# A change to a kernel

A Trainium2 kernel in raw Bass. Each change is traced through the code before it is run; then its result is given, and at the end why.

## The inputs

From the reference program:

~~~python
D_MODEL = 1024
BATCH = 1
SEQ = 256
DEPTH = 2
GRID_W = 64
CTX_LEN = 256
HEAD_DIM = 64
ROPE_PAIRS_PER_AXIS = HEAD_DIM // 4
ROPE_THETA = 10000.0
EPS = 1e-6
Q_BLOCK = 128
NA_HEADS = 8
WIN_ROWS = 8
WIN_COLS = 16
GQA_HEADS = 8
GQA_KV_HEADS = 2
NA_W = NA_HEADS * HEAD_DIM
GQA_Q_W = GQA_HEADS * HEAD_DIM
GQA_KV_W = GQA_KV_HEADS * HEAD_DIM
AB_SPLITS = [NA_W, 2 * NA_W, 3 * NA_W, 3 * NA_W + GQA_Q_W, 3 * NA_W + GQA_Q_W + GQA_KV_W]
AB_IN = 3 * NA_W + GQA_Q_W + 2 * GQA_KV_W
AB_OUT = NA_W + GQA_Q_W
DIFF_HEADS = D_MODEL // (2 * HEAD_DIM)
DIFF_W = DIFF_HEADS * 2 * HEAD_DIM
DIFF_IN = 3 * DIFF_W
N_EXPERTS = 64
TOP_K = 8
D_EXPERT = D_MODEL // 4
ROUTED_SCALE = 2.5
MOE_BLOCK = 128
N_EVEN = (DEPTH + 1) // 2
N_ODD = DEPTH // 2
kernel_name = 'hybrid_na_gqa_diffattn_moe_dit'
_drawn_inputs = setup_inputs
def setup_inputs(seed: int = 0) -> dict:
    key = jax.random.key(seed)
    keys = jax.random.split(key, 29)
    D, E, F = D_MODEL, N_EXPERTS, D_EXPERT
    def normal(i, shape, scale):
        return jax.random.normal(keys[i], shape, jnp.float32) * scale
    def gain(i, shape):
        return 1.0 + normal(i, shape, 0.05)
    return {
        'x': normal(0, (BATCH, SEQ, D), 1.0),
        'c': normal(1, (BATCH, D), 1.0),
        'ctx': normal(2, (BATCH, CTX_LEN, D), 1.0),
        'c_ctx': normal(3, (D,), 1.0),
        'ada_w': normal(4, (DEPTH, D, 6 * D), 0.5 * D ** -0.5),
        'ada_b': normal(5, (DEPTH, 6 * D), 0.02),
        'norm_mix': gain(6, (DEPTH, D)),
        'norm_ffn': gain(7, (DEPTH, D)),
        'ab_w_in': normal(8, (N_EVEN, D, AB_IN), D ** -0.5),
        'ab_w_out': normal(9, (N_EVEN, AB_OUT, D), AB_OUT ** -0.5),
        'na_rpb': normal(10, (N_EVEN, NA_HEADS, 2 * WIN_ROWS - 1, 2 * WIN_COLS - 1), 0.05),
        'gqa_q_gain': gain(11, (N_EVEN, HEAD_DIM)),
        'gqa_k_gain': gain(12, (N_EVEN, HEAD_DIM)),
        'diff_w_in': normal(13, (N_ODD, D, DIFF_IN), D ** -0.5),
        'diff_w_out': normal(14, (N_ODD, DIFF_W, D), DIFF_W ** -0.5),
        'diff_lq1': normal(15, (N_ODD, HEAD_DIM), 0.1),
        'diff_lk1': normal(16, (N_ODD, HEAD_DIM), 0.1),
        'diff_lq2': normal(17, (N_ODD, HEAD_DIM), 0.1),
        'diff_lk2': normal(18, (N_ODD, HEAD_DIM), 0.1),
        'diff_sub_gain': gain(19, (N_ODD, 2 * HEAD_DIM)),
        'router_w': normal(20, (DEPTH, D, E), D ** -0.5),
        'router_bias': normal(21, (DEPTH, E), 0.01),
        'expert_w_gate': normal(22, (DEPTH, E, D, F), D ** -0.5),
        'expert_w_up': normal(23, (DEPTH, E, D, F), D ** -0.5),
        'expert_w_down': normal(24, (DEPTH, E, F, D), F ** -0.5),
        'shared_w_gate': normal(25, (DEPTH, D, F), D ** -0.5),
        'shared_w_up': normal(26, (DEPTH, D, F), D ** -0.5),
        'shared_w_down': normal(27, (DEPTH, F, D), F ** -0.5),
        'final_norm': gain(28, (D,)),
    }
def setup_inputs(seed=0):
    import zlib
    import numpy as np
    out = dict(_drawn_inputs(seed))
    spreads = {}
    factors = {'na_rpb': 8.0,
     'gqa_q_gain': 5.254,
     'gqa_k_gain': 6.732,
     'diff_lk1': 2.781,
     'diff_lk2': 3.674,
     'diff_sub_gain': 3.006}
    for name, (base, spread) in spreads.items():
        noise = np.random.default_rng([zlib.crc32(name.encode()), seed]).standard_normal(out[name].shape)
        drawn = base * np.exp(spread * noise) if base else spread * noise
        out[name] = jnp.asarray(drawn.astype(out[name].dtype))
    for name, factor in factors.items():
        out[name] = (out[name] * factor).astype(out[name].dtype)
    return out
~~~

## The kernel

This version passes the check below. Parts that the changes do not touch are left out, as marked.

~~~python
from contextlib import ExitStack
import numpy as np
import concourse.bass as bass
from concourse import mybir
F32 = mybir.dt.float32
BF16 = mybir.dt.bfloat16
I32 = mybir.dt.int32
ALU = mybir.AluOpType
ACT = mybir.ActivationFunctionType
AX = mybir.AxisListType.X
P = 128
D = 1024
KD = D // P
CTX = 256
LAT = 256
GRID_W = 64
WIN_COLS = 16
WIN_ROWS = 8
HEAD = 64
# ... lines 20 to 23 left out
DIFF_HEADS = 8
EPS = 1e-6
SCALE = HEAD ** -0.5
E = 64
# ... lines 28 to 32 left out
STREAMS = 2
TILES = (CTX + LAT) // P
SLOTS = 128
BIG = 16384
MASKED = -1e30
# ... lines 38 to 55 left out
    for half in range(2):
# ... lines 57 to 74 left out
    row, column = (t // GRID_W).astype(np.float32), (t % GRID_W).astype(np.float32)
# ... lines 76 to 83 left out
class Stage:
    def __init__(self, nc, name):
        self.nc, self.name, self.sems, self.stack = nc, name, [], ExitStack()
    def __enter__(self):
        return self
    def sb(self, name, shape, dt=F32):
        return self.stack.enter_context(self.nc.sbuf_tensor(f"{self.name}_{name}", shape, dt))
    def sem(self, name):
        s = self.stack.enter_context(self.nc.semaphore(f"{self.name}_{name}"))
        self.sems.append(s)
        return s
# ... lines 95 to 100 left out
                def _(sp):
                    for s in self.sems:
                        sp.sem_clear(s)
        self.stack.close()
class Chain:
    def __init__(self, eng, sem):
        self.eng, self.sem, self.n = eng, sem, 0
    def __call__(self, ins):
        self.n += 1
        ins.then_inc(self.sem, 1)
        self.eng.wait_ge(self.sem, self.n)
BLOCK = 512
STREAM = 4
AB_FIRST = 3
class Stream:
# ... lines 116 to 131 left out
    def feed(self, sp, upto, first, used=None):
        for n in range(self.fed, upto):
            if n - STREAM >= first:
                sp.wait_ge(*used(n - STREAM - first))
            src = self.blocks[n]
            sp.dma_start(self.at(n)[:, :, 0:src.shape[-1]], src).then_inc(self.loaded[n % STREAM], 16)
        self.fed = max(self.fed, upto)
    def at(self, n):
        return self.wb[:, n % STREAM, :].rearrange("p (k n) -> p k n", n=BLOCK)
    def take(self, pe, n):
        pe.wait_ge(self.loaded[n % STREAM], 16 * (n // STREAM + 1))
        return self.at(n)
class Core:
    def __init__(self, nc, ctx, a):
        def sb(name, shape, dt=F32):
            return ctx.enter_context(nc.sbuf_tensor(name, shape, dt))
# ... lines 148 to 151 left out
        self.mod = sb("mod", [P, 2, 6 * KD, STREAMS])
        self.amp = sb("amp", [P, 2, 2, STREAMS, KD])
        self.hT = sb("hT", [P, KD, TILES * P])
        self.silu = sb("silu", [P, KD, 32])
        self.wb = sb("wb", [P, STREAM, KD * BLOCK])
# ... lines 157 to 162 stand in the diff
        flat = self.pool[:, i:i + n].rearrange("p i c -> p (i c)")
        return flat.rearrange("p (t c) -> p t c", c=512 if n == 1 else D)
    def gate_column(self, layer, which, stream, k):
        return self.mod[:, layer, (2 + 3 * which) * KD + k, stream:stream + 1]
    def shift_column(self, layer, which, stream, k):
        return self.mod[:, layer, 3 * which * KD + k, stream:stream + 1]
class Modulation:
    def __init__(self, core, st, jobs, first, sum_banks, col_banks):
        self.core, self.jobs, self.first = core, jobs, first
        self.sum_banks, self.col_banks = sum_banks, col_banks
        self.part = st.sb("part", [P, 2, BLOCK])
        self.sums_ready, self.part_ready = st.sem("sums_ready"), st.sem("part_ready")
        self.colsum_ready, self.col_done = st.sem("colsum_ready"), st.sem("col_done")
# ... lines 176 to 178 left out
        core, nc = self.core, self.core.nc
# ... lines 180 to 182 left out
        bank = self.sum_banks[n % len(self.sum_banks)]
# ... lines 184 to 189 left out
        core, nc = self.core, self.core.nc
# ... lines 191 to 193 left out
        bank = self.col_banks[n % len(self.col_banks)]
# ... lines 195 to 202 left out
        bank = self.sum_banks[n % len(self.sum_banks)]
# ... lines 204 to 206 left out
        layer, block = self.jobs[n]
# ... lines 208 to 210 left out
    def dve_finish(self, dve, link):
        core, nc = self.core, self.core.nc
        dve.wait_ge(self.col_done, len(self.jobs))
        per = BLOCK // P
        for layer in sorted({l for l, _ in self.jobs}):
# ... lines 216 to 220 left out
            for which in range(2):
                at = (3 * which + 1) * KD
                if not lo <= at < hi:
                    continue
                gain = core.cols[:, 12 * KD + 16 * which + KD * layer:][:, 0:KD]
                for s in range(STREAMS):
# ... lines 227 to 232 stand in the diff
    nc = core.nc
    with Stage(nc, "adaln") as st:
# ... lines 235 to 241 stand in the diff
            @block.sync
            def _(sp):
                sp.dma_start(cond[:, 0, :], a["c_ctx"].rearrange("(p k) -> p k", k=KD)).then_inc(cond_in, 16)
# ... lines 245 to 265 stand in the diff
                for n in range(MOD_FIRST):
                    m.pe_sums(pe, n)
                    if n == 0:
                        pe.wait_ge(const_in, 16)
# ... lines 270 to 272 left out
                pe.wait_ge(rows_in, 48)
                nc.tensor.transpose(core.ps[:, 6, 0:P], rows[:], core.c("ident")).then_inc(rowsT, 1)
            @block.vector
            def _(dve):
# ... lines 277 to 280 left out
                link(nc.vector.reciprocal(tmp[:, 0, :], tmp[:, 1, :]))
                nc.vector.tensor_tensor(core.silu[:, :, 0:STREAMS].rearrange("p k s -> p s k"), cond[:],
                                        tmp[:, 0, :].rearrange("p (s k) -> p s k", s=STREAMS),
                                        ALU.mult).then_inc(silu_ready, 1)
                for n in range(MOD_FIRST):
# ... lines 286 to 324 stand in the diff
                    core.amp[:, layer, which, s, k:k + 1], core.shift_column(layer, which, s, k))
        with nc.Block() as block:
            @block.sync
            def _(sp):
                if sync:
# ... lines 330 to 336 stand in the diff
                    nc.scalar.activation(out, src, ACT.Identity, scale=amp, bias=shift).then_inc(taken[1], 1)
# ... lines 338 to 344 stand in the diff
                        mm = nc.tensor.transpose(core.ps[:, n % 8, j * P:(j + 1) * P],
                                                 xn[:, 2 * i + j, k * P:(k + 1) * P], core.c("ident"))
# ... lines 347 to 354 stand in the diff
                    nc.vector.tensor_scalar(out, src, amp, shift, ALU.mult, ALU.add).then_inc(taken[0], 1)
def rotate(nc, link, pairs, tmp, cos, sin):
# ... lines 357 to 367 left out
class QKNorm:
    ITEMS = [("q", c) for c in range(4)] + [("k", g) for g in range(GQA_KV)]
    def __init__(self, core, st, a, w):
        self.core, self.a, self.w = core, a, w
        self.gain = st.sb("gain", [P, 2, HEAD])
        self.sq = st.sb("sq", [P, TILES, GQA_HEADS * HEAD])
        self.ss = st.sb("ss", [P, 4, TILES * GQA_HEADS])
# ... lines 375 to 377 left out
        self.gains_in, self.own = st.sem("gains_in"), st.sem("own")
        self.var_ready, self.root_ready = st.sem("var_ready"), st.sem("root_ready")
        self.qk_ready, self.turned = st.sem("qk_ready"), st.sem("turned")
        self.taken = [st.sem("taken_dve"), st.sem("taken_act")]
# ... lines 382 to 384 left out
    def act_root(self, act):
        nc = self.core.nc
        act.wait_ge(self.var_ready, 1)
        nc.scalar.activation(self.ss[:, 2, :], self.ss[:, 1, :], ACT.Sqrt)
        nc.scalar.activation(self.sk[:, 2, :], self.sk[:, 1, :], ACT.Sqrt).then_inc(self.root_ready, 1)
# ... lines 390 to 401 left out
        core, nc = self.core, self.core.nc
        gain, sq, ss, sk, tmp, kdup = self.gain, self.sq, self.ss, self.sk, self.tmp, self.kdup
        q, k = self.w.qb, self.w.kvb[:, :, 0:GQA_KV * HEAD]
        link = Chain(dve, self.own)
# ... lines 406 to 443 left out
                mm = nc.tensor.transpose(self.core.ps[:, n, t * P:(t + 1) * P], src, self.core.c("ident"))
# ... lines 445 to 453 left out
        summed, taken = st.sem("summed"), st.sem("taken")
        blocks = [3, 4, 0, 1, 2]
        items = [(b, j) for b in blocks for j in range(4)]
# ... lines 457 to 463 left out
            def _(sp):
                qk.load(sp)
                core.stream.feed(sp, core.stream.end["ab_w_in_rest"] + STREAM, first, lambda b: (summed, 4 * b + 4))
# ... lines 467 to 501 left out
            def _(dve):
                dve.wait_ge(taken, 8)
                qk.dve_norm(dve)
                qk.dve_take(dve)
            @block.scalar
            def _(act):
                for n, (b, j) in enumerate(items):
                    if n == 8:
                        qk.act_root(act)
                    act.wait_ge(summed, n + 1)
                    nc.scalar.activation(target(b, j), core.ps[:, n % 8, 0:widths[b]], ACT.Copy,
                                         scale=SCALE if b == 0 else 1.0).then_inc(taken, 1)
                qk.act_take(act)
def attend_even(core, w):
    nc = core.nc
    with Stage(nc, "attn0") as st:
# ... lines 518 to 524 left out
        turned, pT_ready, summed, out_done = st.sem("turned"), st.sem("pT_ready"), st.sem("summed"), st.sem("out_done")
        own, rest_own = st.sem("own"), st.sem("rest_own")
        items = [(h, s, i) for h in range(HEADS) for s in range(STREAMS) for i in range(2)]
# ... lines 528 to 548 left out
        with nc.Block() as block:
            @block.sync
            def _(sp):
                core.stream.feed(sp, core.stream.end["ab_w_out"], rest.first, rest.used)
# ... lines 553 to 636 left out
            def _(act):
# ... lines 638 to 651 left out
                for n in range(N):
                    nk = keys(items[n][1])
                    act.wait_ge(max_ready, n + 1)
                    nc.scalar.activation(p[:, n % 4, 0:nk], core.ps[:, n % 2, 0:nk], ACT.Exp, bias=mx[:, n % 4, 1:2],
                                         accum_out=mx[:, n % 4, 2:3]).then_inc(exp_ready, 1)
# ... lines 657 to 663 left out
            def _(pool):
                for n in (n for n in range(len(items)) if n % 3 != 2):
                    nk = keys(items[n][1])
                    pool.wait_ge(recip_ready, n + 1)
                    if n >= 4:
                        pool.wait_ge(turned, n - 3)
                    nc.gpsimd.tensor_scalar(pn[:, n % 4, 0:nk], p[:, n % 4, 0:nk], mx[:, n % 4, 3:4], None,
                                            ALU.mult).then_inc(norm_pool, 1)
def project_out(core, a, layer, which_w, w, tiles, oT_at):
    nc = core.nc
    streams = sorted({t // 2 for t in tiles})
    with Stage(nc, f"out{layer}") as st:
        diag = st.sb("diag", [P, len(streams), KD, P])
        grow = st.sb("grow", [P, len(streams), D])
        prod = st.sb("prod", [P, 2, 512])
# ... lines 679 to 685 stand in the diff
                for i, s in enumerate(streams):
                    pe.wait_ge(diag_ready, i + 1)
                    for half in range(2):
                        for k in range(4):
                            mm = nc.tensor.matmul(core.ps[:, 6 + half, k * P:(k + 1) * P], core.c("ones"),
# ... lines 691 to 697 stand in the diff
                    for k in range(KD):
                        mm = nc.tensor.matmul(core.ps[:, n % 6, :], core.hT[:, k, oT_at(t)], wo[:, k, :],
                                              start=k == 0, stop=k == KD - 1)
                    mm.then_inc(summed, 1)
            @block.vector
            def _(dve):
                for i, s in enumerate(streams):
                    for k in range(KD):
                        ins = nc.vector.tensor_scalar(diag[:, i, k, :], core.c("ident"),
                                                      core.gate_column(layer, 0, s, k), None, ALU.mult)
                    ins.then_inc(diag_ready, 1)
                for i, s in enumerate(streams):
# ... lines 710 to 716 stand in the diff
                    nc.vector.tensor_tensor(prod[:, n % 2, :], core.ps[:, n % 6, :],
                                            grow[:, streams.index(t // 2), cols], ALU.mult).then_inc(own, 1)
# ... lines 719 to 724 stand in the diff
        def sb(name, shape):
            return stack.enter_context(nc.sbuf_tensor(name, shape, F32))
        self.qaT, self.kaT, self.va, self.qb, self.qbT = (core.piece(i) for i in range(5))
        self.kvb = sb("kvb", [P, TILES, 2 * GQA_KV * HEAD])
        self.kbT = sb("kbT", [P, GQA_KV, 512])
        self.bias = sb("na_bias", [P, NA_HEADS, REL, GRID_W])
        self.rpb_rows = nc.dram_tensor("rpb_rows", (NA_HEADS * (2 * WIN_ROWS - 1), P), F32, kind="Internal").ap()
# ... lines 732 to 740 left out
def route(core, a, r, sw, layer, tiles):
# ... lines 742 to 744 left out
    with Stage(nc, f"route{layer}") as st:
# ... lines 746 to 758 left out
        turned, taken, rows_out = st.sem("turned"), [st.sem("taken_dve"), st.sem("taken_act")], st.sem("rows_out")
        gu_ready, silu_ready, hid_ready = st.sem("gu_ready"), st.sem("silu_ready"), st.sem("hid_ready")
        hidT_turned, hidT_ready, down_ready = st.sem("hidT_turned"), st.sem("hidT_ready"), st.sem("down_ready")
        down_taken, own, parts_ready = st.sem("down_taken"), st.sem("own"), st.sem("parts_ready")
        gu_bank = lambda i: (4, 1)[i % 2]
        back = [(i, half) for i in range(NT) for half in range(2)]
        with nc.Block() as block:
            @block.sync
            def _(sp):
                r.load_first_experts(sp)
                for i in range(NT):
                    sp.wait_ge(taken[0], i + 1)
                    sp.wait_ge(taken[1], i + 1)
                    sp.dma_start(r.h_rows[i * P:(i + 1) * P, :], hrow[:, i, :]).then_inc(rows_out, 16)
                sp.wait_ge(rows_out, 16 * NT)
            @block.tensor
            def _(pe):
                def h(k, i):
                    return core.hT[:, k, (t0 + i) * P:(t0 + i + 1) * P]
                pe.wait_ge(rw_in, 16)
                for i in range(NT):
                    for k in range(KD):
# ... lines 781 to 793 stand in the diff
                        pe.wait_ge(taken[0], NT)
                    if i >= 2:
# ... lines 796 to 824 left out
                mm.then_inc(placed, 1)
                for j in range(NT):
# ... lines 827 to 832 stand in the diff
                down(NS - 1)
            @block.scalar
            def _(act):
# ... lines 836 to 838 left out
                for i in range(NT):
                    act.wait_ge(turned, 2 * i + 2)
                    nc.scalar.copy(hrow[:, i, 512:D], core.ps[:, 2, :]).then_inc(taken[1], 1)
# ... lines 842 to 909 left out
class SharedWeights:
    def __init__(self, core, stack, a, layer):
        nc = core.nc
        def sb(name, shape):
            return stack.enter_context(nc.sbuf_tensor(f"{name}{layer}", shape, F32))
        self.a, self.layer = a, layer
        self.rw, self.bias = sb("rw", [P, KD, E]), sb("rbias", [P, E])
        self.wgu, self.wd = sb("sh_wgu", [P, KD, 2, F]), sb("sh_wd", [P, KF, D])
        self.rw_in, self.bias_in, self.wgu_in, self.wd_in = (
            nc.alloc_semaphore(f"{n}{layer}") for n in ("rw_in", "bias_in", "wgu_in", "wd_in"))
# ... lines 920 to 926 left out
class Routing:
    def __init__(self, core, stack, a, layer, NT):
        nc = core.nc
        def sb(name, shape, dt=F32):
            return stack.enter_context(nc.sbuf_tensor(f"{name}{layer}", shape, dt))
# ... lines 932 to 947 left out
RING = 4
GROUP = 8
GROUPS = E // GROUP
def experts(core, a, r, sw, layer, tiles):
    nc = core.nc
    NT = len(tiles)
# ... lines 954 to 1096 left out
                mm = nc.tensor.transpose(core.ps[:, 6, k * P:(k + 1) * P], hid[:, s % 2, k:F:KF], core.c("ident"))
# ... lines 1098 to 1138 left out
                mm = nc.tensor.transpose(core.ps[:, 6, k * P:(k + 1) * P], hid[:, j, k * P:(k + 1) * P], core.c("ident"))
# ... lines 1140 to 1255 left out
            def _(sp):
                sp_pass(sp, 0, True)
                further(sp, lambda base, b: sp_pass(sp, base, False))
            @block.gpsimd
            def _(pool):
                last_row, last_out = pool.to_reg(T - 1), pool.to_reg(T * TOP_K - 1)
                bounds[:] = [last_row, last_out]
                nc.gpsimd.memset(xs[:], 0.0).then_inc(cleared, 1)
                pool.wait_ge(cleared, 1)
                pool_pass(pool, 0, True)
                further(pool, lambda base, b: pool_pass(pool, base, False))
                for i in range(2):
                    pool.wait_ge(scattered[i], 16 * (E // 2))
            @block.scalar
            def _(act):
                act_pass(act, 0, True)
                further(act, lambda base, b: act_pass(act, base, False))
            @block.vector
            def _(dve):
                dve_pass(dve, 0, True, 0)
                further(dve, lambda base, b: dve_pass(dve, base, False, b))
            @block.tensor
            def _(pe):
                pe_pass(pe, 0, True)
                further(pe, lambda base, b: pe_pass(pe, base, False))
def combine(core, r, layer, tiles):
    nc = core.nc
    streams = sorted({t // 2 for t in tiles})
    with Stage(nc, f"combine{layer}") as st:
# ... lines 1285 to 1290 stand in the diff
        y_view = r.y_rows.rearrange("(t p k) d -> t p k d", p=P, k=TOP_K)
        with nc.Block() as block:
            @block.sync
            def _(sp):
                for i in range(len(tiles)):
                    if i >= 2:
                        sp.wait_ge(summed, i - 1)
                    sp.dma_start(yr[:, i % 2], y_view[i]).then_inc(y_in[i % 2], 16)
# ... lines 1299 to 1309 left out
            def _(pool):
                link = Chain(pool, pool_own)
                for i in range(len(tiles)):
                    pool.wait_ge(y_in[i % 2], 16 * (i // 2 + 1))
                    v = yr[:, i % 2]
                    link(nc.gpsimd.tensor_tensor(v[:, 0], v[:, 0], v[:, 1], ALU.add))
                    nc.gpsimd.tensor_tensor(v[:, 0], v[:, 0], v[:, 2], ALU.add).then_inc(pool_summed, 1)
            @block.vector
            def _(dve):
                link = Chain(dve, own)
                for i, s in enumerate(streams):
                    if i >= 1:
                        dve.wait_ge(spread, i)
                    for k in range(KD):
                        ins = nc.vector.tensor_scalar(diag[:, k, :], core.c("ident"), core.gate_column(layer, 1, s, k),
                                                      None, ALU.mult)
                    ins.then_inc(diag_ready, 1)
# ... lines 1327 to 1329 left out
                for i, t in enumerate(tiles):
# ... lines 1331 to 1334 left out
                    link(nc.vector.tensor_tensor(v[:, 4], v[:, 4], v[:, 5], ALU.add))
                    link(nc.vector.tensor_tensor(v[:, 3], v[:, 3], v[:, 4], ALU.add))
                    dve.wait_ge(pool_summed, i + 1)
                    link(nc.vector.tensor_tensor(v[:, 3], v[:, 3], v[:, 0], ALU.add))
                    if i == 0:
# ... lines 1340 to 1345 stand in the diff
        norm_transpose(core, layer, 1, sorted({t // 2 for t in tiles}), sw.load)
        route(core, a, r, sw, layer, tiles)
        experts(core, a, r, sw, layer, tiles)
def combine_project(core, a, r, w):
# ... lines 1350 to 1354 left out
    with Stage(nc, "mix1") as st:
# ... lines 1356 to 1358 left out
        ss, rs = st.sb("ss", [P, TILES]), st.sb("rs", [P, 3, TILES])
        y_in = [st.sem("y_in0"), st.sem("y_in1")]
        y_used, x_ready, own = st.sem("y_used"), st.sem("x_ready"), st.sem("own")
        diag_ready, spread, gates_ready = st.sem("diag_ready"), st.sem("spread"), st.sem("gates_ready")
        sq_ready, var_ready, root_ready, row_ready = (st.sem(n) for n in ("sq", "var", "root", "row"))
        turned, h_dve, h_act = st.sem("turned"), st.sem("h_dve"), st.sem("h_act")
        summed, kv_taken, q_taken = st.sem("summed"), st.sem("kv_taken"), st.sem("q_taken")
        y_view = r.y_rows.rearrange("(t p k) d -> t p k d", p=P, k=TOP_K)
        items = [(t, b) for t in range(TILES) for b in range(kv)] + [(t, kv + b) for t in (2, 3) for b in range(2)]
        xn = r.shared
# ... lines 1369 to 1432 left out
                        ins = nc.vector.tensor_scalar(diag[:, k, :], core.c("ident"), core.gate_column(0, 1, s, k),
                                                      None, ALU.mult)
# ... lines 1435 to 1504 left out
def turn_odd(core, a, w):
    nc = core.nc
    with Stage(nc, "turn1") as st:
        lam = st.sb("lam", [P, 4, HEAD])
        dots = st.sb("dots", [P, 4])
        lam_in, own = st.sem("lam_in"), st.sem("own")
        dots_ready, exps_ready = st.sem("dots_ready"), st.sem("exps_ready")
        turned, taken = st.sem("turned"), [st.sem("taken_dve"), st.sem("taken_act")]
        items = [("k", c, 0) for c in range(KD)] + [("k", c, 1) for c in range(KD)] + [("q", c, 1) for c in range(KD)]
        def target(kind, c, s):
            return w.kT[:, c, s * CTX:(s + 1) * CTX] if kind == "k" else w.qT[:, c, :]
        with nc.Block() as block:
            @block.sync
            def _(sp):
                for i, name in enumerate(("diff_lq1", "diff_lk1", "diff_lq2", "diff_lk2")):
                    sp.dma_start(lam[:, i, :], a[name].to_broadcast([P, HEAD])).then_inc(lam_in, 16)
                sp.dma_start(w.sub_gain[:], a["diff_sub_gain"].to_broadcast([P, 2 * HEAD])).then_inc(lam_in, 16)
# ... lines 1522 to 1532 left out
            def _(act):
                for n in range(1, len(items), 2):
                    act.wait_ge(turned, n + 1)
                    nc.scalar.copy(target(*items[n]), core.ps[:, n % 8, 0:CTX]).then_inc(taken[1], 1)
                act.wait_ge(dots_ready, 1)
                nc.scalar.activation(dots[:, 2:4], dots[:, 0:2], ACT.Exp).then_inc(exps_ready, 1)
            @block.vector
            def _(dve):
                link = Chain(dve, own)
                def take(n):
                    dve.wait_ge(turned, n + 1)
                    nc.vector.tensor_copy(target(*items[n]), core.ps[:, n % 8, 0:CTX]).then_inc(taken[0], 1)
# ... lines 1545 to 1547 left out
                for i in range(2):
                    link(nc.vector.tensor_tensor(lam[:, 2 * i, :], lam[:, 2 * i, :], lam[:, 2 * i + 1, :], ALU.mult))
                    ins = nc.vector.tensor_reduce(dots[:, i:i + 1], lam[:, 2 * i, :], AX, ALU.add)
                ins.then_inc(dots_ready, 1)
# ... lines 1552 to 1555 left out
def attend_odd(core, w):
    nc = core.nc
    KEYS = CTX + LAT
    with Stage(nc, "attn1") as st:
        p = st.sb("p", [P, 4, 2, KEYS])
        pd = st.sb("pd", [P, 2, KEYS])
# ... lines 1562 to 1567 stand in the diff
        (scored, max_own, max_ready, exp_ready, recip_ready, scaled, mixed, turned, pT_ready, summed,
         o_taken) = (st.sem(n) for n in names)
        items = [(h, t) for h in range(DIFF_HEADS) for t in range(2)]
        N = len(items)
        with nc.Block() as block:
            @block.tensor
            def _(pe):
# ... lines 1575 to 1583 left out
                def turn(n):
# ... lines 1585 to 1587 left out
                    for kt in range(4):
                        mm = nc.tensor.transpose(core.ps[:, 2 + n % 2, kt * P:(kt + 1) * P],
                                                 pd[:, n % 2, kt * P:(kt + 1) * P], core.c("ident"))
                    mm.then_inc(turned, 1)
                def weigh(n):
                    h, t = items[n]
# ... lines 1594 to 1599 stand in the diff
                    mm.then_inc(summed, 1)
                for n in range(N + 4):
                    if n < N:
# ... lines 1603 to 1608 left out
            def _(act):
                def exps(n):
# ... lines 1611 to 1613 left out
                    for c in range(2):
                        ins = nc.scalar.activation(p[:, n % 4, c, :], core.ps[:, sc(n) + c, :], ACT.Exp,
                                                   bias=mx[:, n % 4, 1, c:c + 1], accum_out=sm[:, n % 4, c:c + 1])
                    ins.then_inc(exp_ready, 1)
                def take_turned(n):
                    act.wait_ge(turned, n + 1)
# ... lines 1620 to 1630 stand in the diff
                    pool.wait_ge(recip_ready, n + 1)
                    nc.gpsimd.tensor_scalar(p[:, n % 4, 1, :], p[:, n % 4, 1, :], sm[:, n % 4, 3:4], w.neg_lam[:, 0:1],
                                            ALU.mult, ALU.mult).then_inc(scaled, 1)
            @block.vector
            def _(dve):
                def take_max(n):
# ... lines 1637 to 1639 left out
                    nc.vector.tensor_reduce(mx[:, n % 4, 0, :], core.ps[:, sc(n):sc(n) + 2, :], AX, ALU.max).then_inc(max_own, 1)
                    dve.wait_ge(max_own, n + 1)
                    nc.vector.tensor_scalar(mx[:, n % 4, 1, :], mx[:, n % 4, 0, :], -1.0, None, ALU.mult).then_inc(max_ready, 1)
                def recip(n):
                    dve.wait_ge(exp_ready, n + 1)
                    nc.vector.reciprocal(sm[:, n % 4, 2:4], sm[:, n % 4, 0:2]).then_inc(recip_ready, 1)
                def mix(n):
                    dve.wait_ge(scaled, n + 1)
                    if n >= 2:
                        dve.wait_ge(turned, n - 1)
# ... lines 1650 to 1664 left out
def norm_heads(core, w):
    nc = core.nc
    H = DIFF_HEADS
    with Stage(nc, "subnorm") as st:
        sq = st.sb("sq", [P, 2 * H, 2 * HEAD])
        rs = st.sb("rs", [P, 4, 2 * H])
        own, var_ready, root_ready, o_ready, turned, taken = (
            st.sem(n) for n in ("own", "var_ready", "root_ready", "o_ready", "turned", "taken"))
        o = w.o[:].rearrange("p t h d -> p (t h) d")
        with nc.Block() as block:
# ... lines 1675 to 1683 stand in the diff
                    for h in range(H):
                        n = t * H + h
                        ins = nc.vector.scalar_tensor_tensor(out=sq[:, n, :], in0=o[:, n, :], scalar=rs[:, 3, n:n + 1],
                                                             in1=w.sub_gain[:], op0=ALU.mult, op1=ALU.mult)
                    ins.then_inc(o_ready, 1)
                for n in range(4):
                    dve.wait_ge(turned, n + 1)
                    t, half = n // 2, n % 2
                    nc.vector.tensor_copy(core.hT[:, 4 * half:4 * half + 4, t * P:(t + 1) * P],
                                          core.ps[:, n, :].rearrange("p (h q) -> p h q", q=P)).then_inc(taken, 1)
            @block.scalar
            def _(act):
                act.wait_ge(var_ready, 1)
                nc.scalar.activation(rs[:, 2, :], rs[:, 1, :], ACT.Sqrt).then_inc(root_ready, 1)
            @block.tensor
            def _(pe):
                for n in range(4):
                    pe.wait_ge(o_ready, n // 2 + 1)
                    for i in range(4):
                        mm = nc.tensor.transpose(core.ps[:, n, i * P:(i + 1) * P], sq[:, 4 * n + i, :], core.c("ident"))
                    mm.then_inc(turned, 1)
class OddBuffers:
    def __init__(self, core):
        self.nc = core.nc
        self.k, self.v = core.piece(0, 2), core.piece(2, 2)
        self.q = core.pool[:, 4, :].rearrange("p (t d) -> p t d", t=2)
    def more(self, stack):
        def sb(name, shape):
# ... lines 1712 to 1717 stand in the diff
    with ExitStack() as stack:
        w.more(stack)
        turn_odd(core, a, w)
        attend_odd(core, w)
        norm_heads(core, w)
        project_out(core, a, 1, "diff_w_out", w, [2, 3], lambda t: slice((t - 2) * P, (t - 1) * P))
# ... lines 1724 to 1735 stand in the diff
                sp.dma_start(gain[:], a["final_norm"].rearrange("(o d) -> o d", o=1).to_broadcast([P, D])).then_inc(gain_in, 16)
                for i in range(2):
# ... lines 1738 to 1753 stand in the diff
        core = Core(nc, ctx, a)
        modulation(core, a)
# ... lines 1756 to 1785 left out
~~~

## The check

Each version is built for the chip and then run in the instruction-level simulator with its race detector on. The run must end, and the outputs must be finite and agree with the reference within bounds. A version can fail by a data race, a semaphore race, a deadlock, NaN or inf, wrong values, a read of memory that it has not written, or a refusal by the build. The simulator fills memory that was never written with NaN and refuses most reads of bytes that still belong to an earlier tile. The race detector takes semaphore waits and drains, with what follows from them, as order. Queue order serves between TensorE's matmuls and transposes, except in the row-tile case below; on another engine it does not order a compute instruction's write after an earlier compute instruction's read, whatever the distance. It also counts as data races, when nothing orders them, two engines on one PSUM bank and 32-partition quadrant, reads included; two matmuls from different row tiles of one tiling mode into one bank and quadrant; and two Pool instructions in which different Q7 cores both read or both write the same 16 partitions, the cores being counted from each operand's start partition. A wait on an engine's compute instruction covers its earlier compute instructions. Most reads of SBUF or PSUM bytes last written under another tensor's name are refused, padding included.

## Change 1, to the kernel above

~~~diff
--- before.py
+++ after.py
@@ -157,6 +157,7 @@
         self.pool = sb("pool", [P, 5, 2 * D])
         self.stream = Stream(nc, self.wb, a)
         self.ps = ctx.enter_context(nc.psum_tensor("ps", [P, 8, 512], F32))
+        self.xn = self.piece(0, 2)
     def c(self, name):
         return self.const[:, CONST[name][0]:CONST[name][1]]
     def piece(self, i, n=1):
@@ -227,6 +228,29 @@
                     link(nc.vector.scalar_tensor_tensor(out=core.amp[:, layer, which, s, :],
                                                         in0=core.mod[:, layer, at:at + KD, s], scalar=1.0,
                                                         in1=gain, op0=ALU.add, op1=ALU.mult))
+class RowNorm:
+    def __init__(self, core, st, tiles):
+        self.core, self.tiles = core, tiles
+        self.ss, self.rs = st.sb("ss", [P, TILES]), st.sb("rs", [P, 3, TILES])
+        self.sq_ready, self.var_ready, self.root_ready = st.sem("sq"), st.sem("var"), st.sem("root")
+        self.row_ready, self.inverse = st.sem("row"), st.sem("inverse")
+    def act_square(self, act, i):
+        self.core.nc.scalar.activation(self.core.xn[:, i, :], self.core.x[:, self.tiles[i], :], ACT.Square,
+                                       accum_out=self.ss[:, i:i + 1]).then_inc(self.sq_ready, 1)
+    def act_root(self, act, i):
+        act.wait_ge(self.var_ready, i + 1)
+        self.core.nc.scalar.activation(self.rs[:, 1, i:i + 1], self.rs[:, 0, i:i + 1],
+                                       ACT.Sqrt).then_inc(self.root_ready, 1)
+    def dve_rows(self, dve, i):
+        nc, rs = self.core.nc, self.rs
+        dve.wait_ge(self.sq_ready, i + 1)
+        nc.vector.tensor_scalar(rs[:, 0, i:i + 1], self.ss[:, i:i + 1], 1.0 / D, EPS, ALU.mult,
+                                ALU.add).then_inc(self.var_ready, 1)
+        dve.wait_ge(self.root_ready, i + 1)
+        nc.vector.reciprocal(rs[:, 2, i:i + 1], rs[:, 1, i:i + 1]).then_inc(self.inverse, 1)
+        dve.wait_ge(self.inverse, i + 1)
+        nc.vector.tensor_scalar(self.core.xn[:, i, :], self.core.x[:, self.tiles[i], :], rs[:, 2, i:i + 1], None,
+                                ALU.mult).then_inc(self.row_ready, 1)
 MOD_BLOCKS = 6 * D // BLOCK
 MOD_FIRST = 2 * D // BLOCK
 def modulation(core, a):
@@ -235,7 +259,9 @@
         rows = st.sb("rows", [P, P])
         cond = st.sb("cond", [P, STREAMS, KD])
         tmp = st.sb("tmp", [P, 2, STREAMS * KD])
-        const_in, rows_in, cond_in, x_in = (st.sem(n) for n in ("const_in", "rows_in", "cond_in", "x_in"))
+        const_in, rows_in, cond_in = (st.sem(n) for n in ("const_in", "rows_in", "cond_in"))
+        x_in = [st.sem(f"x_in{s}") for s in range(STREAMS)]
+        norm = RowNorm(core, st, list(range(TILES)))
         e_ready, silu_ready, rowsT, own = (st.sem(n) for n in ("e_ready", "silu_ready", "rowsT", "own"))
         m = Modulation(core, st, [(0, b) for b in range(MOD_FIRST)], 0, [0, 1, 2, 3], [4, 5])
         with nc.Block() as block:
@@ -245,21 +271,24 @@
                 sp.dma_start(cond[:, 1, :], a["c"].rearrange("o (p k) -> (o p) k", k=KD)).then_inc(cond_in, 16)
                 core.stream.feed(sp, 2, 0)
                 sp.dma_start(core.const[:], a["consts"]).then_inc(const_in, 16)
-                core.stream.feed(sp, STREAM, 0)
+                sp.dma_start(core.x[:, 0:2], a["ctx"].rearrange("o (t p) d -> p (o t) d", p=P)).then_inc(x_in[0], 16)
+                core.stream.feed(sp, 3, 0)
+                sp.dma_start(core.x[:, 2:4], a["x"].rearrange("o (t p) d -> p (o t) d", p=P)).then_inc(x_in[1], 16)
                 nb = 2 * 6 * KD
                 sp.dma_start(rows[0:nb, :], a["ada_b"].rearrange("l (j p) -> (l j) p", p=P)).then_inc(rows_in, 16)
                 sp.dma_start(rows[nb:nb + 16, :], a["norm_mix"].rearrange("l (j p) -> (l j) p", p=P)).then_inc(rows_in, 16)
                 sp.dma_start(rows[nb + 16:nb + 32, :], a["norm_ffn"].rearrange("l (j p) -> (l j) p", p=P)).then_inc(rows_in, 16)
                 core.stream.feed(sp, MOD_FIRST, 0, m.used)
-                sp.dma_start(core.x[:, 0:2], a["ctx"].rearrange("o (t p) d -> p (o t) d", p=P)).then_inc(x_in, 16)
-                sp.dma_start(core.x[:, 2:4], a["x"].rearrange("o (t p) d -> p (o t) d", p=P)).then_inc(x_in, 16)
                 core.stream.feed(sp, MOD_FIRST + STREAM, 0, m.used)
-                sp.wait_ge(x_in, 32)
             @block.scalar
             def _(act):
                 act.wait_ge(cond_in, 32)
                 nc.scalar.activation(tmp[:, 0, :], cond[:].rearrange("p s k -> p (s k)"), ACT.Exp,
                                      scale=-1.0).then_inc(e_ready, 1)
+                for i in range(TILES):
+                    act.wait_ge(x_in[i // 2], 16)
+                    norm.act_square(act, i)
+                    norm.act_root(act, i)
             @block.tensor
             def _(pe):
                 pe.wait_ge(silu_ready, 1)
@@ -286,39 +315,21 @@
                     m.dve_part(dve, n)
                     if n >= 1:
                         m.dve_take(dve, n - 1)
+                    if n < MOD_FIRST - 1:
+                        norm.dve_rows(dve, n)
                 m.dve_take(dve, MOD_FIRST - 1)
+                for i in range(MOD_FIRST - 1, TILES):
+                    norm.dve_rows(dve, i)
                 dve.wait_ge(rowsT, 1)
                 link(nc.vector.tensor_copy(core.cols[:], core.ps[:, 6, 0:P]))
                 m.dve_finish(dve, link)
-def rms_rows(core, tiles, out, ss, rs, sq_ready, root_ready, var_ready):
-    nc, n = core.nc, len(tiles)
-    def on_act(act):
-        for i, t in enumerate(tiles):
-            ins = nc.scalar.activation(out[:, i, :], core.x[:, t, :], ACT.Square, accum_out=ss[:, i:i + 1])
-        ins.then_inc(sq_ready, 1)
-        act.wait_ge(var_ready, 1)
-        nc.scalar.activation(rs[:, 1, 0:n], rs[:, 0, 0:n], ACT.Sqrt).then_inc(root_ready, 1)
-    def on_dve(dve, link, row_ready):
-        dve.wait_ge(sq_ready, 1)
-        nc.vector.tensor_scalar(rs[:, 0, 0:n], ss[:, 0:n], 1.0 / D, EPS, ALU.mult, ALU.add).then_inc(var_ready, 1)
-        dve.wait_ge(root_ready, 1)
-        link(nc.vector.reciprocal(rs[:, 2, 0:n], rs[:, 1, 0:n]))
-        for i, t in enumerate(tiles):
-            nc.vector.tensor_scalar(out[:, i, :], core.x[:, t, :], rs[:, 2, i:i + 1], None,
-                                    ALU.mult).then_inc(row_ready, 1)
-    return on_act, on_dve
 def norm_transpose(core, layer, which, streams, sync=None):
     nc = core.nc
     name = f"norm{layer}{which}"
-    tiles = [2 * s + i for s in streams for i in range(2)]
     with Stage(nc, name) as st:
-        xn = st.sb("xn", [P, len(tiles), D])
-        ss, rs = st.sb("ss", [P, TILES]), st.sb("rs", [P, 3, TILES])
-        sq_ready, var_ready, root_ready = st.sem("sq"), st.sem("var"), st.sem("root")
-        row_ready, turned, taken = st.sem("row"), st.sem("turned"), [st.sem("taken_dve"), st.sem("taken_act")]
-        own = st.sem("own")
+        xn = core.xn
+        turned, taken = st.sem("turned"), [st.sem("taken_dve"), st.sem("taken_act")]
         items = [(i, s, k) for i, s in enumerate(streams) for k in range(KD)]
-        on_act, on_dve = rms_rows(core, tiles, xn, ss, rs, sq_ready, root_ready, var_ready)
         def scaled(n, engine):
             i, s, k = items[n]
             return (core.hT[:, k, s * CTX:s * CTX + CTX], core.ps[:, n % 8, 0:CTX],
@@ -330,7 +341,6 @@
                     sync(sp)
             @block.scalar
             def _(act):
-                on_act(act)
                 for n in range(1, len(items), 2):
                     act.wait_ge(turned, n + 1)
                     out, src, amp, shift = scaled(n, act)
@@ -338,7 +348,6 @@
             @block.tensor
             def _(pe):
                 for n, (i, s, k) in enumerate(items):
-                    pe.wait_ge(row_ready, 2 * i + 2)
                     if n >= 8:
                         pe.wait_ge(taken[n % 2], (n - 8) // 2 + 1)
                     for j in range(2):
@@ -347,8 +356,6 @@
                     mm.then_inc(turned, 1)
             @block.vector
             def _(dve):
-                link = Chain(dve, own)
-                on_dve(dve, link, row_ready)
                 for n in range(0, len(items), 2):
                     dve.wait_ge(turned, n + 1)
                     out, src, amp, shift = scaled(n, dve)
@@ -679,7 +686,8 @@
         diag_ready, spread, gates_ready = st.sem("diag_ready"), st.sem("spread"), st.sem("gates_ready")
         summed, added, own = st.sem("summed"), st.sem("added"), st.sem("own")
         first = core.stream.start[which_w]
-        items = [(half, t) for half in range(2) for t in tiles]
+        items = [(t, half) for t in tiles for half in range(2)]
+        norm = RowNorm(core, st, tiles)
         with nc.Block() as block:
             @block.tensor
             def _(pe):
@@ -691,7 +699,7 @@
                                                   diag[:, i, 4 * half + k, :], start=True, stop=True)
                     mm.then_inc(spread, 1)
                     pe.wait_ge(gates_ready, i + 1)
-                for n, (half, t) in enumerate(items):
+                for n, (t, half) in enumerate(items):
                     wo = core.stream.take(pe, first + half)
                     if n >= 6:
                         pe.wait_ge(added, n - 5)
@@ -710,7 +718,7 @@
                     dve.wait_ge(spread, i + 1)
                     nc.vector.tensor_copy(grow[:, i, :].rearrange("p (h c) -> p h c", h=2),
                                           core.ps[:, 6:8, :]).then_inc(gates_ready, 1)
-                for n, (half, t) in enumerate(items):
+                for n, (t, half) in enumerate(items):
                     dve.wait_ge(summed, n + 1)
                     dve.wait_ge(gates_ready, len(streams))
                     cols = slice(half * 512, (half + 1) * 512)
@@ -719,6 +727,15 @@
                     dve.wait_ge(own, n + 1)
                     nc.vector.tensor_tensor(core.x[:, t, cols], core.x[:, t, cols], prod[:, n % 2, :],
                                             ALU.add).then_inc(added, 1)
+                    if half == 0 and n >= 2:
+                        norm.dve_rows(dve, n // 2 - 1)
+                norm.dve_rows(dve, len(tiles) - 1)
+            @block.scalar
+            def _(act):
+                for i in range(len(tiles)):
+                    act.wait_ge(added, 2 * i + 2)
+                    norm.act_square(act, i)
+                    norm.act_root(act, i)
 class EvenBuffers:
     def __init__(self, core, stack):
         nc = core.nc
@@ -781,13 +798,6 @@
                         mm = nc.tensor.matmul(core.ps[:, 0, i * E:(i + 1) * E], h(k, i), rw[:, k, :],
                                               start=k == 0, stop=k == KD - 1)
                 mm.then_inc(logits, 1)
-                for n, (i, half) in enumerate(back):
-                    if n >= 2:
-                        pe.wait_ge(taken[n % 2], (n - 2) // 2 + 1)
-                    for k in range(4):
-                        mm = nc.tensor.transpose(core.ps[:, 1 + n % 2, k * P:(k + 1) * P], h(4 * half + k, i),
-                                                 core.c("ident"))
-                    mm.then_inc(turned, 1)
                 def gate_up(i):
                     pe.wait_ge(wgu_in, 32)
                     if i == 1:
@@ -827,6 +837,13 @@
                     mm = nc.tensor.matmul(core.ps[:, 0, 0:E], core.c("ones"), mask[:, j, :], start=j == 0,
                                           stop=j == NT - 1)
                 mm.then_inc(counted, 1)
+                for n, (i, half) in enumerate(back):
+                    if n >= 2:
+                        pe.wait_ge(taken[n % 2], (n - 2) // 2 + 1)
+                    for k in range(4):
+                        mm = nc.tensor.transpose(core.ps[:, 1 + n % 2, k * P:(k + 1) * P], h(4 * half + k, i),
+                                                 core.c("ident"))
+                    mm.then_inc(turned, 1)
                 for i in range(1, NS):
                     gate_up(i)
                     down(i - 1)
@@ -1285,6 +1302,7 @@
         yr = core.wb[:].rearrange("p (i s) (k d) -> p i (s k) d", i=2, d=D)
         diag = st.sb("diag", [P, KD, P])
         grow = st.sb("grow", [P, len(streams), D])
+        norm = RowNorm(core, st, tiles)
         y_in = [st.sem("y_in0"), st.sem("y_in1")]
         diag_ready, spread, gates_ready = st.sem("diag_ready"), st.sem("spread"), st.sem("gates_ready")
         own, summed, pool_own, pool_summed = st.sem("own"), st.sem("summed"), st.sem("pool_own"), st.sem("pool_summed")
@@ -1340,6 +1358,13 @@
                         dve.wait_ge(gates_ready, len(streams))
                     link(nc.vector.tensor_tensor(v[:, 3], v[:, 3], grow[:, streams.index(t // 2), :], ALU.mult))
                     nc.vector.tensor_tensor(core.x[:, t, :], core.x[:, t, :], v[:, 3], ALU.add).then_inc(summed, 1)
+                    norm.dve_rows(dve, i)
+            @block.scalar
+            def _(act):
+                for i in range(len(tiles)):
+                    act.wait_ge(summed, i + 1)
+                    norm.act_square(act, i)
+                    norm.act_root(act, i)
 def moe(core, a, layer, tiles, r):
     with ExitStack() as stack:
         sw = SharedWeights(core, stack, a, layer)
@@ -1562,6 +1587,8 @@
         pT = st.sb("pT", [P, 2, 4, P])
         mx = st.sb("mx", [P, 4, 2, 2])
         sm = st.sb("sm", [P, 4, 4])
+        sq = st.sb("sq", [P, P])
+        o_squared = st.sem("o_squared")
         sc = lambda n: (0, 6)[n % 2]
         names = ("scored", "max_own", "max_ready", "exp_ready", "recip_ready", "scaled", "mixed", "turned",
                  "pT_ready", "summed", "o_taken")
@@ -1594,6 +1621,7 @@
                     pe.wait_ge(pT_ready, n + 1)
                     if n >= 2:
                         pe.wait_ge(o_taken, n - 1)
+                        pe.wait_ge(o_squared, n - 1)
                     for kt in range(4):
                         mm = nc.tensor.matmul(core.ps[:, 4 + n % 2, 0:P], pT[:, n % 2, kt, :],
                                               w.v[:, kt, h * P:(h + 1) * P], start=kt == 0, stop=kt == 3)
@@ -1620,11 +1648,19 @@
                     if n >= 2:
                         act.wait_ge(summed, n - 1)
                     nc.scalar.copy(pT[:, n % 2].rearrange("p k q -> p (k q)"), core.ps[:, 2 + n % 2, :]).then_inc(pT_ready, 1)
-                for n in range(N + 3):
+                def square_out(n):
+                    act.wait_ge(summed, n + 1)
+                    h, t = items[n]
+                    at = DIFF_HEADS * t + h
+                    nc.scalar.activation(sq[:], core.ps[:, 4 + n % 2, 0:P], ACT.Square,
+                                         accum_out=w.o_sq[:, at:at + 1]).then_inc(o_squared, 1)
+                for n in range(N + 5):
                     if n < N:
                         exps(n)
-                    if n >= 3:
+                    if 3 <= n < N + 3:
                         take_turned(n - 3)
+                    if 5 <= n:
+                        square_out(n - 5)
             @block.gpsimd
             def _(pool):
                 for n in range(N):
@@ -1675,9 +1711,7 @@
             @block.vector
             def _(dve):
                 link = Chain(dve, own)
-                link(nc.vector.tensor_tensor(sq[:], o, o, ALU.mult))
-                link(nc.vector.tensor_reduce(rs[:, 0, :], sq[:], AX, ALU.add))
-                nc.vector.tensor_scalar(rs[:, 1, :], rs[:, 0, :], 1.0 / P, EPS, ALU.mult, ALU.add).then_inc(var_ready, 1)
+                nc.vector.tensor_scalar(rs[:, 1, :], w.o_sq[:], 1.0 / P, EPS, ALU.mult, ALU.add).then_inc(var_ready, 1)
                 dve.wait_ge(root_ready, 1)
                 link(nc.vector.reciprocal(rs[:, 3, :], rs[:, 2, :]))
                 for t in range(2):
@@ -1712,6 +1746,7 @@
             return stack.enter_context(self.nc.sbuf_tensor(name, shape, F32))
         self.qT, self.kT = sb("qT1", [P, KD, LAT]), sb("kT1", [P, KD, CTX + LAT])
         self.o = sb("o1", [P, 2, DIFF_HEADS, 2 * HEAD])
+        self.o_sq = sb("o_sq", [P, 2 * DIFF_HEADS])
         self.sub_gain = sb("sub_gain", [P, 2 * HEAD])
         self.neg_lam = sb("neg_lam", [P, 1])
 def layer_odd(core, a, w):
@@ -1724,12 +1759,9 @@
 def finish(core, a, out):
     nc = core.nc
     with Stage(nc, "final") as st:
-        xn = st.sb("xn", [P, 2, D])
+        xn = core.xn
         gain = st.sb("gain", [P, D])
-        ss, rs = st.sb("ss", [P, 2]), st.sb("rs", [P, 3, 2])
-        sq_ready, var_ready, root_ready = st.sem("sq"), st.sem("var"), st.sem("root")
-        row_ready, own, gain_in, done, stored = (st.sem(n) for n in ("row", "own", "gain_in", "done", "stored"))
-        on_act, on_dve = rms_rows(core, [2, 3], xn, ss, rs, sq_ready, root_ready, var_ready)
+        gain_in, done, stored = (st.sem(n) for n in ("gain_in", "done", "stored"))
         with nc.Block() as block:
             @block.sync
             def _(sp):
@@ -1738,16 +1770,10 @@
                     sp.wait_ge(done, i + 1)
                     sp.dma_start(out[0, i * P:(i + 1) * P, :], xn[:, i, :]).then_inc(stored, 16)
                 sp.wait_ge(stored, 32)
-            @block.scalar
-            def _(act):
-                on_act(act)
             @block.vector
             def _(dve):
-                link = Chain(dve, own)
-                on_dve(dve, link, row_ready)
                 dve.wait_ge(gain_in, 16)
                 for i in range(2):
-                    dve.wait_ge(row_ready, i + 1)
                     nc.vector.tensor_tensor(xn[:, i, :], xn[:, i, :], gain[:], ALU.mult).then_inc(done, 1)
 def backbone(nc, a, out):
     with ExitStack() as ctx:
~~~

### Trace

1. The hunks in order.
- Core: `self.xn = self.piece(0, 2)`, pool pieces 0 and 1 viewed as [P, 4, D].
- New `RowNorm`: `ss`, `rs`, semaphores `sq`, `var`, `root`, `row`, `inverse`, one tile at a time.
- `modulation`: `x_in` split per stream, x loads moved earlier, Square and Sqrt on ACT, `dve_rows` inside the DVE loop.
- `rms_rows` removed; `norm_transpose` loses `row_ready`, `own` and its private `xn`.
- `project_out`: items become tile-major; `RowNorm` and an ACT block added.
- `route`: the `back` transposes (banks 1, 2, `turned`, `taken`) move to after `counted`.
- `combine`: `RowNorm` and an ACT block added.
- `attend_odd`: `sq`, `o_squared`, `square_out` reading bank `4 + n % 2`; ACT loop runs to N + 5.
- `norm_heads`: reads `w.o_sq` instead of reducing; `o_sq` is [P, 16].
- `finish`: uses `core.xn`, loses the ACT block and `row_ready`.

2. Shape of `xn`. The pool is [P, 5, 2048]. Two pieces give 4096 columns, and `c=D` makes four rows of 1024. Indices 0..3 fit TILES = 4. Writes go under the name `pool`, and so do the reads.

3. `RowNorm` handshake for tile i. ACT Square writes `xn[:, i]` and `ss[:, i]`, raising `sq` to i + 1. DVE waits `sq_ready, i + 1`, writes `rs[:, 0, i]`, raises `var`. ACT waits `var_ready, i + 1`, takes the root, raises `root`. DVE waits on it, takes the reciprocal, waits `inverse, i + 1`, then overwrites `xn[:, i]`. That overwrite follows the ACT write through `sq_ready`. Each tile has its own column of `ss` and `rs`, so no slot is reused. All operands are fp32 in SBUF.

4. `modulation`. MOD_FIRST = 2048 / 512 = 4. SP order: `feed(sp, 2)` blocks 0, 1; consts; ctx; `feed(sp, 3)` block 2; x; rows; `feed(sp, 4)` block 3 (3 − 4 < 0, no wait); then blocks 4..7 with `used`. The x loads sit ahead of any SP wait. Each `x_in[s]` has one DMA, and ACT waits 16 on both, which replaces the removed `sp.wait_ge(x_in, 32)`. DVE reads `core.x` after `sq_ready`, which follows that wait. DVE runs rows 0, 1, 2 at n = 0, 1, 2 and row 3 after the loop. ACT needs only x and `var_ready`, so no cycle forms. The Exp writes `tmp`, untouched by the new instructions.

5. `norm_transpose`. The removed `pe.wait_ge(row_ready, 2 * i + 2)` ordered the transposes after the row writes. These writes now lie in an earlier stage. The head of the stage exit, in lines 95 to 100, is left out; only the `sem_clear` loop and `self.stack.close()` are printed. This point is not settled from the printed lines. For streams [1], i = 0 reads `xn` rows 0, 1, and `project_out` with tiles [2, 3] writes rows 0, 1, which agrees.

6. `project_out`, four tiles, eight items. n = 0: tile 0, half 0, bank 0. n = 1: half 1, `added` reaches 2, ACT squares row 0. n = 2: `dve_rows(dve, 0)`. n = 4 gives row 1, n = 6 row 2, and the last call row 3. n = 6 uses bank 0 again behind `pe.wait_ge(added, 1)`. `take` for both halves waits on loads already issued or fed elsewhere; the count does not depend on item order. DVE's read of `x[:, t]` follows `sq_ready`, which follows `added`. Does writing `xn` clobber live pool data? Pieces 0, 1 are `qaT`, `kaT` in layer 0 and `k` in layer 1; the printed projection reads `hT` and `wo` only.

7. `combine`. `summed` reaches i + 1, ACT squares, and DVE's `dve_rows(dve, i)` waits for it. The SP wait `summed, i - 1` is unchanged. Whether `r.shared` lies in pieces 0, 1 is in lines 932 to 947, left out. `finish` reads rows 0, 1 written here.

8. `route`. The block that moved carries `taken[n % 2]` waits and raises `turned`. It now follows `placed` and `counted`. A cycle arises if DVE or ACT takes the turned rows before producing `mask`, since PE needs `mask` before `counted`. ACT's printed order puts `act.wait_ge(turned, 2 * i + 2)` after only three unseen lines (836 to 838). The DVE order, lines 842 to 909, is left out. Also `gate_up(i)` waits `taken[0], NT` only for i == 1; the place of `gate_up(0)` is in lines 796 to 824, left out. A hang is possible here, but the printed lines do not show it.

9. `attend_odd`, bank `4 + n % 2`. PE writes `core.ps[:, 4 + n % 2, 0:P]` in `weigh(n)` and raises `summed` to n + 1. N = 16. The new reader is `square_out(n)` on ACT: `act.wait_ge(summed, n + 1)`, then a read of all 128 partitions of that bank. PE's rewrite at n + 2 waits `o_squared, n + 1` (the line `pe.wait_ge(o_squared, n - 1)`), so PE against ACT is closed.

10. The second reader of that bank. `o_taken` releases the bank to PE, so some instruction copies it to `w.o` and raises `o_taken`. The ACT block is printed almost whole: `exps`, `take_turned`, `square_out`, and none raises `o_taken`. GpSimd cannot touch PSUM. That leaves DVE, whose lines 1650 to 1664 hold it. Is ACT's read ordered with DVE's? `o_squared` is new, and its only wait in the diff is PE's; DVE never waits on it. `square_out` never waits on `o_taken`.

11. Indirect order, n = 0. ACT runs `exps(5)`, `take_turned(2)`, `square_out(0)` in trip 5. `take_turned(2)` waits `turned` 3 and `summed` 1. `turned` 3 needs DVE's `mix(2)`; whether DVE's take of item 0 precedes `mix(2)` is unseen. `weigh(0)` needs `pT_ready` 1, from ACT trip 3, and PE's loop of N + 4 trips puts it last in the pipeline, so the take of item 0 belongs late in DVE's order. The waits at the head of `exps` (1611 to 1613) are also unseen.

12. Last trips. In trip 20 ACT runs neither `exps` nor `take_turned`; `square_out(15)` waits only `summed` 16. ACT's earlier knowledge ends with `take_turned(15)` in trip 18, waiting `turned` 16 and `summed` 14. `weigh(15)` needs `pT_ready` 16, from that very instruction, and DVE's take of item 15 must follow `weigh(15)`. PE's waits in `weigh(15)` cover `o_taken` 14 only. So ACT has no path to DVE's take of item 15, and DVE has none to `square_out(15)`. Both read bank 5, all four quadrants. The Trainium skill, page PSUM — Partial Sum Buffer, states that two engines on one bank and quadrant collide even when both only read, and the check counts that as a race.

13. Neighbours on ACT. Every `square_out` writes the same `sq[:]` with no wait of its own; PE's `o_squared` wait reaches `summed` two items later, so items n and n + 1 have queue order only. This is a lesser write-after-write suspicion of the same class. `at = 8t + h` matches the `(t h)` order of `norm_heads`, and 16 columns are all written.

14. Weighing. Steps 2 to 4, 6 and 7 close on printed lines. Step 12 gives an unordered pair of ACT and DVE reads on bank 5, independent of schedule, and probably on earlier items too. The hang of step 8 would come earlier in the run, in layer 0, but it rests on unseen lines and is only possible. The certain fault ranks first: the forecast is a PSUM bank race in `attend_odd`.

Verdict before the run: it fails with a data race (chance of passing: 5 in 100).

### Result

The version failed with a data race.

~~~text
PsumBankConflict: PSUM bank conflict (core 0): Activation READ(ps) and the earlier DVE READ(ps) both use PSUM bank 4, partitions 0-31, and nothing orders them: the earlier instruction is DVE instruction #1304 and engine Activation is only synchronized with DVE instructions through #1301.
Prior Instruction I-10781 : DVE TensorCopy wait:S[attn1_summed]>=1 out=[dt.float32@o1_set:[[2048, 128], [1, 128]]] in=[dt.float32@ps_set+2048:[[4096, 128], [1, 128]]]  update:S[attn1_o_taken]++1
Current Instruction I-10588 : ACT Activation wait:S[attn1_summed]>=1 out=[dt.float32@attn1_sq_set:[[128, 128], [1, 128]], dt.float32@o_sq_set:[[16, 128], [1, 1]]] in=[dt.float32@ps_set+2048:[[4096, 128], [1, 128]], 0, 1, 0] func=ActivationFunctionType.Square  update:S[attn1_o_squared]++1
Prior Instruction Traceback:
  File
~~~

## Trying a fix

Steps 10 to 12 found it: `attn1_summed` at 1 releases both I-10781, DVE's copy (#1304), and I-10588, ACT's Square, onto bank 4. ACT knows DVE only through #1301. ACT must wait for `o_taken`; step 13's shared `sq` also needs `o_squared`. The traceback is cut.

~~~diff
--- before.py
+++ after.py
@@ -1650,5 +1650,7 @@
                     nc.scalar.copy(pT[:, n % 2].rearrange("p k q -> p (k q)"), core.ps[:, 2 + n % 2, :]).then_inc(pT_ready, 1)
                 def square_out(n):
-                    act.wait_ge(summed, n + 1)
+                    act.wait_ge(o_taken, n + 1)
+                    if n >= 1:
+                        act.wait_ge(o_squared, n)
                     h, t = items[n]
                     at = DIFF_HEADS * t + h
~~~

`o_taken` n + 1 puts each Square after DVE's copy, which itself waited for `summed`; PE's two waits keep the rewrite behind both. The `o_squared` wait orders successive writes of `sq`. The new risk is a cycle through DVE's left-out loop, but #1304 had already run before the first Square, so that is unlikely. No space is added. A later fault in layer 1 could still have been hidden. Chance of passing: 84 in 100.

The patched version passed the check.

The run confirms that ScalarE's wait on `o_taken` removes the conflict without a hang; the patched version was not run on a chip. This cures the fault. It gives up the overlap of the two reads, which was the hazard. The `o_squared` wait was not tested alone, so "also needs" is not proven. That `o_taken` n + 1 stands for the copy of item n is printed for item 0 only, in the message; for the later items it rests on VectorE's left-out lines, and the clean run agrees with it. Making VectorE's copy wait for `o_squared` would be the other place, but that line is left out.

## Why change 1 failed

The deciding rule stands in the message and in the Trainium skill, page PSUM — Partial Sum Buffer: two engines on one bank and 32-partition quadrant collide even when both only read. Before the change the printed ScalarE code of `attend_odd` did not read banks 4 and 5, and `summed` and `o_taken` ordered VectorE's copy against TensorE. On a chip, overlapping reads raise a collision error and mostly return wrong data according to that page; not run.

The trace in hindsight. Steps 10 and 12 decided it. Step 12 says that ACT's earlier knowledge ends with `take_turned(15)` in trip 18, but `square_out(14)` in trip 19 still waits `summed` 15; through `weigh(14)` that reaches only `o_taken` 13, so the conclusion stands. Step 10 inferred the VectorE reader by elimination from left-out lines, and the message confirms it. Step 11 left item 0 open; the conflict comes there, before step 12's item 15 on bank 5. Step 14 counts step 7 among the steps that close on printed lines, which is false: step 7 itself leaves the place of `r.shared` to left-out lines. Steps 5, 7 and 8 rested on left-out lines; the patched version ran to the end with outputs in bounds, so step 8's hang did not occur and nothing in the check bears out the open points of steps 5 and 7. Step 13's single `sq[:]` stays in the patched version behind a wait for the preceding `o_squared`; whether it would be reported alone is not run.

To carry over. When a change adds a ScalarE or VectorE read of a PSUM bank that the other engine already evacuates, look, wherever the two share a 32-partition quadrant, for waits that order one reader after the other, directly or through another engine; both waiting on the same matmul semaphore orders each after TensorE but not after the other.
